# Expert output stores through `y_dram` and the Pool engine's wait before the combine gather

A Trainium2 kernel in raw Bass, reviewed for correctness before it was run.

## The reference

~~~python
import math
import jax, jax.numpy as jnp
from jax import lax
import numpy as np
D_MODEL = 1024
BATCH = 1
SEQ = 512
DEPTH = 2
GRID_W = 64
Q_BLOCK = 128
HEAD_DIM = 64
EPS = 1e-6
A_HEADS = 8
A_KV_HEADS = 2
A_GROUP = A_HEADS // A_KV_HEADS
A_WIDTH = A_HEADS * HEAD_DIM
A_KV_WIDTH = A_KV_HEADS * HEAD_DIM
ROPE_THETA = 10000.0
B_WIDTH = D_MODEL // 2
B_GROUPS = 8
CONV_WIDTH = 31
EVEN_IN = A_WIDTH + 2 * A_KV_WIDTH + 2 * B_WIDTH
EVEN_MIX = A_WIDTH + B_WIDTH
C_HEADS = 8
C_HEAD_DIM = D_MODEL // (2 * C_HEADS)
C_WIDTH = 2 * C_HEADS * C_HEAD_DIM
ODD_IN = 3 * C_WIDTH
REL_BUCKETS = 32
REL_MAX_DIST = 128
MOE_GROUPS = 4
MOE_PER_GROUP = 8
MOE_EXPERTS = MOE_GROUPS * MOE_PER_GROUP
MOE_TOPK = 2
MOE_HIDDEN = 512
MOE_BLOCK = 128
N_EVEN = (DEPTH + 1) // 2
N_ODD = DEPTH // 2
kernel_name = 'hybrid_gqa_conformer_diffattn_hmoe_encoder'
def _rmsnorm(x, g, eps=EPS):
    xf = x.astype(jnp.float32)
    y = xf * lax.rsqrt(jnp.mean(xf * xf, axis=-1, keepdims=True) + eps)
    return (y * g.astype(jnp.float32)).astype(x.dtype)
def _rope_1d(x, pos):
    m = x.shape[-1] // 2
    inv = ROPE_THETA ** (-jnp.arange(m, dtype=jnp.float32) / m)
    ang = pos.astype(jnp.float32)[:, None] * inv[None, :]
    cos = jnp.cos(ang)[:, None, :]
    sin = jnp.sin(ang)[:, None, :]
    xf = x.astype(jnp.float32)
    x1, x2 = xf[..., :m], xf[..., m:]
    return jnp.concatenate([x1 * cos - x2 * sin, x2 * cos + x1 * sin], axis=-1).astype(x.dtype)
def _grid_positions(seq_len):
    rows = seq_len // GRID_W
    r, c = jnp.meshgrid(jnp.arange(rows, dtype=jnp.int32), jnp.arange(GRID_W, dtype=jnp.int32), indexing='ij')
    return r.reshape(-1), c.reshape(-1)
def _axial_rope(x, row, col):
    half = x.shape[-1] // 2
    return jnp.concatenate([_rope_1d(x[..., :half], row), _rope_1d(x[..., half:], col)], axis=-1)
def _t5_bucket(rel):
    nb = REL_BUCKETS // 2
    max_exact = nb // 2
    ret = jnp.where(rel > 0, nb, 0).astype(jnp.int32)
    n = jnp.abs(rel)
    nf = jnp.maximum(n, 1).astype(jnp.float32)
    large = max_exact + (jnp.log(nf / max_exact) / math.log(REL_MAX_DIST / max_exact) * (nb - max_exact)).astype(jnp.int32)
    large = jnp.minimum(large, nb - 1)
    return ret + jnp.where(n < max_exact, n, large)
def _gqa_axial(q, k, v, q_norm, k_norm):
    B, S = q.shape[0], q.shape[1]
    row, col = _grid_positions(S)
    q = _axial_rope(_rmsnorm(q, q_norm), row, col)
    k = _axial_rope(_rmsnorm(k, k_norm), row, col)
    nb = S // Q_BLOCK
    qb = q.reshape(B, nb, Q_BLOCK, A_KV_HEADS, A_GROUP, HEAD_DIM).transpose(1, 0, 3, 4, 2, 5)
    kt = k.transpose(0, 2, 1, 3)
    vt = v.transpose(0, 2, 1, 3)
    scale = HEAD_DIM ** -0.5
    def block(qblk):
        s = jnp.einsum('bkgqd,bksd->bkgqs', qblk, kt, preferred_element_type=jnp.float32) * scale
        p = jax.nn.softmax(s, axis=-1)
        return jnp.einsum('bkgqs,bksd->bkgqd', p.astype(vt.dtype), vt)
    o = lax.map(block, qb)
    return o.transpose(1, 0, 4, 2, 3, 5).reshape(B, S, A_WIDTH)
def _conformer_conv(u, conv_w, conv_b, gn_g, gn_b):
    B, S = u.shape[0], u.shape[1]
    a, gate = jnp.split(u, 2, axis=-1)
    h = a * jax.nn.sigmoid(gate)
    h = lax.conv_general_dilated(h, conv_w[:, None, :].astype(h.dtype), window_strides=(1,),
                                 padding=[(CONV_WIDTH // 2, CONV_WIDTH // 2)],
                                 dimension_numbers=('NWC', 'WIO', 'NWC'),
                                 feature_group_count=B_WIDTH) + conv_b.astype(h.dtype)
    hf = h.reshape(B, S, B_GROUPS, B_WIDTH // B_GROUPS).astype(jnp.float32)
    mu = jnp.mean(hf, axis=-1, keepdims=True)
    var = jnp.mean(jnp.square(hf - mu), axis=-1, keepdims=True)
    hn = ((hf - mu) * lax.rsqrt(var + 1e-5)).reshape(B, S, B_WIDTH)
    hn = hn * gn_g.astype(jnp.float32) + gn_b.astype(jnp.float32)
    return jax.nn.silu(hn).astype(u.dtype)
def _even_mixer(h, w_in, q_norm, k_norm, conv_w, conv_b, gn_g, gn_b, w_out):
    B, S, _ = h.shape
    z = h @ w_in
    q, k, v, u = jnp.split(z, [A_WIDTH, A_WIDTH + A_KV_WIDTH, A_WIDTH + 2 * A_KV_WIDTH], axis=-1)
    ya = _gqa_axial(q.reshape(B, S, A_HEADS, HEAD_DIM), k.reshape(B, S, A_KV_HEADS, HEAD_DIM),
                    v.reshape(B, S, A_KV_HEADS, HEAD_DIM), q_norm, k_norm)
    yb = _conformer_conv(u, conv_w, conv_b, gn_g, gn_b)
    return jnp.concatenate([ya, yb], axis=-1) @ w_out
def _diff_attention(h, w_in, lq1, lk1, lq2, lk2, subln, w_out, rel_bias, layer_idx):
    B, S, _ = h.shape
    z = h @ w_in
    q, k, v = jnp.split(z, 3, axis=-1)
    q = q.reshape(B, S, C_HEADS, 2, C_HEAD_DIM)
    k = k.reshape(B, S, C_HEADS, 2, C_HEAD_DIM)
    v = v.reshape(B, S, C_HEADS, 2 * C_HEAD_DIM)
    lam_init = 0.8 - 0.6 * math.exp(-0.3 * layer_idx)
    lam = (jnp.exp(jnp.sum(lq1.astype(jnp.float32) * lk1.astype(jnp.float32)))
           - jnp.exp(jnp.sum(lq2.astype(jnp.float32) * lk2.astype(jnp.float32))) + lam_init)
    nb = S // Q_BLOCK
    qb = q.reshape(B, nb, Q_BLOCK, C_HEADS, 2, C_HEAD_DIM).transpose(1, 0, 3, 4, 2, 5)
    kt = k.transpose(0, 2, 3, 1, 4)
    vt = v.transpose(0, 2, 1, 3)
    kpos = jnp.arange(S, dtype=jnp.int32)
    scale = C_HEAD_DIM ** -0.5
    def block(args):
        qblk, i = args
        qpos = i * Q_BLOCK + jnp.arange(Q_BLOCK, dtype=jnp.int32)
        bias = rel_bias[_t5_bucket(kpos[None, :] - qpos[:, None])]
        bias = bias.astype(jnp.float32).transpose(2, 0, 1)
        s = jnp.einsum('bhcqd,bhcsd->bhcqs', qblk, kt, preferred_element_type=jnp.float32) * scale
        p = jax.nn.softmax(s + bias[None, :, None], axis=-1)
        a = p[:, :, 0] - lam * p[:, :, 1]
        return jnp.einsum('bhqs,bhsd->bhqd', a.astype(vt.dtype), vt)
    o = lax.map(block, (qb, jnp.arange(nb, dtype=jnp.int32)))
    o = o.transpose(1, 0, 3, 2, 4).reshape(B, S, C_HEADS, 2 * C_HEAD_DIM)
    o = _rmsnorm(o, subln, 1e-5) * (1.0 - lam_init)
    return o.reshape(B, S, C_WIDTH) @ w_out
def _hier_moe(h, w_group, b_group, w_expert, b_expert, w1, w3, w2):
    B, S, D = h.shape
    N = B * S
    xt = h.reshape(N, D)
    pg = jax.nn.softmax((xt @ w_group).astype(jnp.float32) + b_group.astype(jnp.float32), axis=-1)
    g_val, g_idx = lax.top_k(pg, 1)
    g_val, g_idx = g_val[:, 0], g_idx[:, 0]
    el = ((xt @ w_expert).astype(jnp.float32) + b_expert.astype(jnp.float32)).reshape(N, MOE_GROUPS, MOE_PER_GROUP)
    el_g = el[jnp.arange(N), g_idx]
    pe = jax.nn.softmax(el_g, axis=-1)
    e_val, e_idx = lax.top_k(pe, MOE_TOPK)
    gate = g_val[:, None] * e_val / jnp.sum(e_val, axis=-1, keepdims=True)
    expert_id = g_idx[:, None] * MOE_PER_GROUP + e_idx
    A = N * MOE_TOPK
    flat_e = expert_id.reshape(-1).astype(jnp.int32)
    flat_w = gate.reshape(-1)
    flat_tok = jnp.arange(A, dtype=jnp.int32) // MOE_TOPK
    order = jnp.argsort(flat_e)
    se = flat_e[order]
    counts = jnp.bincount(flat_e, length=MOE_EXPERTS).astype(jnp.int32)
    pcounts = (counts + MOE_BLOCK - 1) // MOE_BLOCK * MOE_BLOCK
    starts = jnp.cumsum(counts) - counts
    pends = jnp.cumsum(pcounts)
    pstarts = pends - pcounts
    dest = pstarts[se] + (jnp.arange(A, dtype=jnp.int32) - starts[se])
    P = A + MOE_EXPERTS * MOE_BLOCK
    n_blk = P // MOE_BLOCK
    buf_tok = jnp.full((P,), N, dtype=jnp.int32).at[dest].set(flat_tok[order])
    buf_w = jnp.zeros((P,), dtype=h.dtype).at[dest].set(flat_w[order].astype(h.dtype))
    blk_e = jnp.minimum(jnp.searchsorted(pends, jnp.arange(n_blk, dtype=jnp.int32) * MOE_BLOCK, side='right'),
                        MOE_EXPERTS - 1).astype(jnp.int32)
    xb = xt.at[buf_tok].get(mode='fill', fill_value=0).reshape(n_blk, MOE_BLOCK, D)
    def expert_block(args):
        xblk, e = args
        return (jax.nn.silu(xblk @ w1[e]) * (xblk @ w3[e])) @ w2[e]
    yb = lax.map(expert_block, (xb, blk_e)).reshape(P, D)
    y = jnp.zeros((N, D), dtype=h.dtype).at[buf_tok].add(yb * buf_w[:, None], mode='drop')
    return y.reshape(B, S, D)
def setup_inputs(seed: int = 0) -> dict:
    key = jax.random.key(seed)
    ks = jax.random.split(key, 32)
    f32 = jnp.float32
    def nrm(k, shape, scale):
        return jax.random.normal(k, shape, f32) * scale
    def gain(k, shape):
        return 1.0 + 0.02 * jax.random.normal(k, shape, f32)
    D = D_MODEL
    return {
        'x': jax.random.normal(ks[0], (BATCH, SEQ, D), f32),
        'norm_mix': gain(ks[1], (DEPTH, D)),
        'norm_ffn': gain(ks[2], (DEPTH, D)),
        'norm_final': gain(ks[3], (D,)),
        'ev_w_in': nrm(ks[4], (N_EVEN, D, EVEN_IN), D ** -0.5),
        'ev_q_norm': gain(ks[5], (N_EVEN, HEAD_DIM)),
        'ev_k_norm': gain(ks[6], (N_EVEN, HEAD_DIM)),
        'ev_conv_w': nrm(ks[7], (N_EVEN, CONV_WIDTH, B_WIDTH), CONV_WIDTH ** -0.5),
        'ev_conv_b': nrm(ks[8], (N_EVEN, B_WIDTH), 0.02),
        'ev_gn_g': gain(ks[9], (N_EVEN, B_WIDTH)),
        'ev_gn_b': nrm(ks[10], (N_EVEN, B_WIDTH), 0.02),
        'ev_w_out': nrm(ks[11], (N_EVEN, EVEN_MIX, D), EVEN_MIX ** -0.5),
        'od_w_in': nrm(ks[12], (N_ODD, D, ODD_IN), D ** -0.5),
        'od_lam_q1': nrm(ks[13], (N_ODD, C_HEAD_DIM), 0.1),
        'od_lam_k1': nrm(ks[14], (N_ODD, C_HEAD_DIM), 0.1),
        'od_lam_q2': nrm(ks[15], (N_ODD, C_HEAD_DIM), 0.1),
        'od_lam_k2': nrm(ks[16], (N_ODD, C_HEAD_DIM), 0.1),
        'od_subln': gain(ks[17], (N_ODD, 2 * C_HEAD_DIM)),
        'od_w_out': nrm(ks[18], (N_ODD, C_WIDTH, D), C_WIDTH ** -0.5),
        'rel_bias': nrm(ks[19], (REL_BUCKETS, C_HEADS), 0.5),
        'moe_w_group': nrm(ks[20], (DEPTH, D, MOE_GROUPS), D ** -0.5),
        'moe_b_group': nrm(ks[21], (DEPTH, MOE_GROUPS), 0.01),
        'moe_w_expert': nrm(ks[22], (DEPTH, D, MOE_EXPERTS), D ** -0.5),
        'moe_b_expert': nrm(ks[23], (DEPTH, MOE_EXPERTS), 0.01),
        'moe_w1': nrm(ks[24], (DEPTH, MOE_EXPERTS, D, MOE_HIDDEN), D ** -0.5),
        'moe_w3': nrm(ks[25], (DEPTH, MOE_EXPERTS, D, MOE_HIDDEN), D ** -0.5),
        'moe_w2': nrm(ks[26], (DEPTH, MOE_EXPERTS, MOE_HIDDEN, D), MOE_HIDDEN ** -0.5),
    }
def reference(x, norm_mix, norm_ffn, norm_final, ev_w_in, ev_q_norm, ev_k_norm, ev_conv_w, ev_conv_b,
              ev_gn_g, ev_gn_b, ev_w_out, od_w_in, od_lam_q1, od_lam_k1, od_lam_q2, od_lam_k2, od_subln,
              od_w_out, rel_bias, moe_w_group, moe_b_group, moe_w_expert, moe_b_expert, moe_w1, moe_w3, moe_w2):
    for l in range(DEPTH):
        h = _rmsnorm(x, norm_mix[l])
        if l % 2 == 0:
            j = l // 2
            x = x + _even_mixer(h, ev_w_in[j], ev_q_norm[j], ev_k_norm[j], ev_conv_w[j], ev_conv_b[j],
                                ev_gn_g[j], ev_gn_b[j], ev_w_out[j])
        else:
            j = l // 2
            x = x + _diff_attention(h, od_w_in[j], od_lam_q1[j], od_lam_k1[j], od_lam_q2[j], od_lam_k2[j],
                                    od_subln[j], od_w_out[j], rel_bias, l)
        h = _rmsnorm(x, norm_ffn[l])
        x = x + _hier_moe(h, moe_w_group[l], moe_b_group[l], moe_w_expert[l], moe_b_expert[l],
                          moe_w1[l], moe_w3[l], moe_w2[l])
    return _rmsnorm(x, norm_final)
_drawn_inputs = setup_inputs
def setup_inputs(seed=0):
    import zlib
    import numpy as np
    out = dict(_drawn_inputs(seed))
    spreads = {}
    factors = {'norm_final': 9.07,
     'ev_q_norm': 5.047,
     'ev_k_norm': 4.614,
     'moe_b_group': 15.189,
     'od_subln': 3.725,
     'moe_b_expert': 2.721}
    for name, (base, spread) in spreads.items():
        noise = np.random.default_rng([zlib.crc32(name.encode()), seed]).standard_normal(out[name].shape)
        drawn = base * np.exp(spread * noise) if base else spread * noise
        out[name] = __import__('jax').numpy.asarray(drawn.astype(out[name].dtype))
    for name, factor in factors.items():
        out[name] = (out[name] * factor).astype(out[name].dtype)
    return out
~~~

## The kernel before

This version failed with a data race:

~~~text
RaceCondition: Single-core race (core 0)
READ(y_dram0) without proper synchronization with prior op WRITE(y_dram0) that updates s_yst_0 to 2705, but this READ only waited on s_yst_0 >= 2689. Both are SDMA packets (numbered per (queue, engine) ring, over the whole run, in the order their producers registered them): prior is packets on HWDGE queue of Activation (qActDynamicHW) engines 0,1,2,3,4,5,6,7,8,9,10,11,12,13,14,15 (#168 on engine 0); current is packet #49 on SWDGE queue 0 (qPoolDynamic) engine 8: different DMA queues, and nothing but a waited semaphore orders packets across queues. Remedy: wait the earlier DMA's semaphore befor [cut]
Prior Instruction I-5112 : ACT DMACopy out=[dt.float32@y_dram0_set:R[Activation_tmp_5110][[1024, 32], [1, 256]], R64[Activation_bcreg1_lo:Activation_bcreg1_hi]] in=[dt.float32@ysb_64_set:[[256, 32], [1, 256]], R64[Activation_bcreg1_lo:Activation_bcreg1_hi]] queue=qActDynamicHW mode=Copy oob_is_err=True cce_op=AluOpType.bypass single_packet=False ant_dge_precooked=True  update:S[s_yst_0]+=16
Current Instruction I-7291 :  PL DMACopy out=[dt.float32@YG_72_set:[[8192, 128], [1, 1024]]] in=[dt.float32@y_dram0_set:[[1024, 2048], [1, 1024]], dt.uint32@sloti_132_set:[[8, 128], [1, 1]], R[Pool_last_index_7289]] queue=qPoolDynamic mode=Copy oob_is_err=True cce_op=AluOpType.bypass single_packet=False ant_dge_precooked=False  update:S[s_yg_0]+=16
~~~

Parts that the change does not touch are left out, as marked.

~~~python
import math
P = 128
T, D = 512, 1024
TT, KD = T // P, D // P
DEPTH = 2
HD = 64
A_HEADS, A_KV = 8, 2
A_HEADS_PER_KV = A_HEADS // A_KV
CONV_W = 31
C_HEADS = 8
NG, NPG, NE = 4, 8, 32
FH = 512
FK = FH // P
HH = FH // 2
SLOT = 32
NTHR = T // SLOT - 1
NBLK = NE + 2 * T // SLOT
RING = 3
LAM_INIT = 0.8 - 0.6 * math.exp(-0.3 * 1)
NB_L0, NB_L1 = 6, 8
REL = 1024
RB_W = T + 3 * P
C_COLS = {}
# ... lines 24 to 29 left out
C_W = _at
P_COLS = {}
# ... lines 32 to 37 left out
P_W = _at
def build(nc, x, consts, params, bucket, norm_final, ev_w_in, ev_w_out, od_w_in, od_w_out, w1, w3, w2, out):
# ... lines 40 to 44 left out
    ALU, ACT, AX = mybir.AluOpType, mybir.ActivationFunctionType, mybir.AxisListType.X
    ctx = ExitStack()
    with ctx:
# ... lines 48 to 61 left out
        KB = 1024
        ctx.enter_context(nc.sbuf_tensor("arena", [P, (nc.sbuf_usable_end - base) // 4 - 64], F32))
# ... lines 64 to 70 left out
        X = keep.take("X", [P, TT, D])
        CT = keep.take("CT", [P, C_W])
        PR = keep.take("PR", [P, P_W])
# ... lines 74 to 83 left out
        HN = rows.take("HN", [P, TT, D])
        PT = Region(rows_at, 16 * KB).take("PT", [P, 2, TT, T])
# ... lines 86 to 102 left out
        YG = Region(ring_at + 96 * KB, 32 * KB).take("YG", [P, 2 * TT, D])
# ... lines 104 to 161 left out
        OH = sm.take("OH", [P, TT, 2, NE])
# ... lines 163 to 178 left out
        BB = ctx.enter_context(nc.psum_tensor("bank", [P, 8, 512], F32))
        B = [BB[:, i, :] for i in range(8)]
        hn_dram = [nc.dram_tensor(f"hn_dram{l}", (T, D), F32, kind="Internal").ap() for l in range(DEPTH)]
        y_dram = [nc.dram_tensor(f"y_dram{l}", (NBLK * SLOT, D), F32, kind="Internal").ap() for l in range(DEPTH)]
        line_dram = nc.dram_tensor("line_dram", (8, REL), F32, kind="Internal").ap()
        def sem(name):
            return ctx.enter_context(nc.semaphore(name))
# ... lines 186 to 222 left out
        s_w2 = [[sem(f"s_w2_{l}_{s}") for s in range(RING)] for l in range(DEPTH)]
        s_icol, s_xg, s_xtr, s_xT, s_g1, s_sg, s_h, s_htr, s_hT, s_g2, s_yev, s_yst = (
            sems2(n) for n in ("s_icol", "s_xg", "s_xtr", "s_xT", "s_g1", "s_sg", "s_h", "s_htr", "s_hT", "s_g2", "s_yev", "s_yst"))
        s_mv = sems2("s_mv")
        s_yg = [sem(f"s_yg_{j}") for j in range(2 * TT)]
# ... lines 228 to 236 left out
        FEATURE_MAJOR = {1, 2, 3, 6, 7, 8, 9}
# ... lines 238 to 310 left out
        def _(sp):
# ... lines 312 to 327 left out
            for l in range(DEPTH):
# ... lines 329 to 337 left out
                else:
                    tot = sp.snap(sp.value_load(blkI[0:1, NE:NE + 1], min_val=NE, max_val=NBLK))
                    sp.wait_ge(s_g2[0], tot)
                    for G in range(NB_L0, NB_L0 + NB_L1 - 1):
                        load_group(sp, G)
# ... lines 343 to 380 left out
                for e in range(NE // RING * RING, NE):
                    refill(e % RING, e)
            tot = sp.snap(sp.value_load(blkI[0:1, NE:NE + 1], min_val=NE, max_val=NBLK))
            sp.wait_ge(s_g2[1], tot)
            sp.dma_start(gfin[:, :], norm_final.rearrange("(a d) -> a d", a=1).broadcast_to([P, D])).then_inc(s_gfin, 16)
            sp.wait_ge(s_out, 16 * TT)
        @block.tensor
        def _(pe):
# ... lines 389 to 399 left out
            def mixer0():
# ... lines 401 to 434 left out
                N = A_HEADS // 2 * TT
# ... lines 436 to 482 left out
            def mixer1():
# ... lines 484 to 504 left out
                N = C_HEADS * TT
# ... lines 506 to 608 left out
        def _(act):
# ... lines 610 to 637 left out
            def mixer0():
# ... lines 639 to 680 left out
                N = A_HEADS // 2 * TT
# ... lines 682 to 710 left out
            def mixer1():
# ... lines 712 to 727 left out
                N = C_HEADS * TT
# ... lines 729 to 786 left out
            def experts(l):
                act.wait_ge(s_bst, 2 * l + 2)
                tot = act.snap(act.value_load(blkI[0:1, NE:NE + 1], min_val=NE, max_val=NBLK))
                act.activation(r4[:, 11, :], r4[:, 4, :], ACT.Copy).then_inc(s_yev[l], 1)
                act.activation(r4[:, 10, :], r4[:, 4, :], ACT.Copy).then_inc(s_yst[l], 1)
                y = y_dram[l].rearrange("(b s) d -> b s d", s=SLOT)
                with act.Fori(0, tot) as b:
                    act.wait_ge(s_g1[l], b + 1)
                    act.activation(sgate[2 * SLOT:P, :], B[1][0:2 * SLOT, 0:HH], ACT.Silu).then_inc(s_sg[l], 1)
                    act.wait_ge(s_htr[l], b + 1)
                    act.activation(hT[:, :, :, :].rearrange("p a c s -> p (a c s)"), B[2][:, 0:4 * SLOT], ACT.Copy).then_inc(s_hT[l], 1)
                    act.wait_ge(s_g2[l], b + 1)
                    act.wait_ge(s_yst[l], 64 * b + 1)
                    act.activation(ysb[:, :], B[3][:, 0:256], ACT.Copy).then_inc(s_yev[l], 1)
                    act.wait_ge(s_yev[l], b + 2)
                    for m in range(4):
                        act.dma_start(y[bass.ds(b, 1), :, m * 256:m * 256 + 256].rearrange("b s n -> (b s) n"),
                                      ysb[m * SLOT:m * SLOT + SLOT, :]).then_inc(s_yst[l], 16)
            for l in range(DEPTH):
                (mixer0, mixer1)[l]()
# ... lines 807 to 813 left out
        def _(dve):
# ... lines 815 to 846 left out
            def add_residual(l, half):
                G = (4, 12)[l] + half
# ... lines 849 to 853 left out
            def mixer0():
# ... lines 855 to 895 left out
                N = A_HEADS // 2 * TT
# ... lines 897 to 928 left out
            def mixer1():
# ... lines 930 to 938 left out
                N = C_HEADS * TT
# ... lines 940 to 966 left out
                    h, qt = n // TT, n % TT
                    if qt == 0:
                        dve.wait_ge(s_wb[h % 2], 16 * (h // 2 + 1))
                    for m in range(2):
                        dve.wait_ge(s_s[1], 2 * n + m + 1)
                        if n >= 2:
                            dve.wait_ge(s_pn[1], n - 1)
                        o = RB_W - 1 - (TT - 1 - qt) * P
                        stop = o - T if o >= T else None
                        dve.tensor_tensor_reduce(out=Pm[:, n % 2, m, :], in0=B[2 * m + n % 2][:, :], in1=Wb[:, h % 2, o:stop:-1],
                                                 scale=1.0, scalar=-3.0e38, op0=ALU.add, op1=ALU.max,
                                                 accum_out=mx[:, 2 * n + m:2 * n + m + 1]).then_inc(s_mx[1], 1)
                    dve.wait_ge(s_mx[1], 2 * n + 2)
                    dve.tensor_scalar(nmx[:, 2 * n:2 * n + 2], mx[:, 2 * n:2 * n + 2], -1.0, None, ALU.mult).then_inc(s_nmx[1], 1)
                    if n >= 1:
                        difference(n - 1)
                    heads(n)
                difference(N - 1)
                for n in range(N, N + 13):
                    if n == N + 4:
                        splits(12, ks=range(4))
                    heads(n)
                splits(12, ks=range(4, KD))
                splits(13)
                add_residual(1, 0)
                add_residual(1, 1)
            def router(l):
                i = 2 * l + 1
                normalise(i)
                dve.wait_ge(s_y0, 32)
                for k in range(0, KD, 2):
                    dve.wait_ge(s_htps, KD * i + k + 1)
                    dve.tensor_scalar(hTf[:, k, :], B[k][:, :], par("nffn")[:, l * KD + k:l * KD + k + 1], None, ALU.mult
                                      ).then_inc(s_hfd, 1)
                step = [0]
                s_v = s_mv[l]
                def count(ins):
                    step[0] += 1
                    ins.then_inc(s_v, 1)
                def link(ins):
                    step[0] += 1
                    ins.then_inc(s_v, 1)
                    dve.wait_ge(s_v, step[0])
                link(dve.memset(g8[:, :, :], -3.0e38))
                dve.wait_ge(s_lgtr, l + 1)
                lgp = B[1][:, 0:TT * 64].rearrange("p (t n) -> p t n", t=TT)[:, :, 0:NG + NE]
                br = par("br").rearrange("p (l n) -> p l n", l=DEPTH)[:, l, :].unsqueeze(1).broadcast_to([P, TT, NG + NE])
                link(dve.tensor_tensor(lg[:, :, :], lgp, br, ALU.add))
                link(dve.tensor_copy(g8[:, :, 0:NG], lg[:, :, 0:NG]))
                for t in range(TT):
                    (link if t == TT - 1 else count)(dve.max(gm[:, t, :], g8[:, t, :]))
                for t in range(TT):
                    (link if t == TT - 1 else count)(dve.max_index(gi[:, t, :], gm[:, t, :], g8[:, t, :]))
                gf = r4[:, 0, :]
                link(dve.tensor_copy(gf, gi[:, :, 0]))
                dve.tensor_tensor(g8[:, :, 0:NG], lg[:, :, 0:NG], gm[:, :, 0:1].broadcast_to([P, TT, NG]), ALU.subtract
                                  ).then_inc(s_rt, 1)
                it = cst("iota")
                link(dve.tensor_tensor(ohg[:, :, :], it[:, 0:NG].unsqueeze(1).broadcast_to([P, TT, NG]), bcast(gf, NG), ALU.is_equal))
                for t in range(TT):
                    (link if t == TT - 1 else count)(dve.tensor_tensor(elw[:, t, :, :], lg[:, t, NG:NG + NE].rearrange("p (g e) -> p g e", g=NG),
                                           bcast(ohg[:, t, :], NPG), ALU.mult))
                for t in range(TT):
                    (link if t == TT - 1 else count)(dve.tensor_reduce(elg[:, t, :], elw[:, t, :, :].rearrange("p g e -> p e g"), AX, ALU.add))
                for t in range(TT):
                    (link if t == TT - 1 else count)(dve.max(em[:, t, :], elg[:, t, :]))
                for t in range(TT):
                    (link if t == TT - 1 else count)(dve.max_index(ei[:, t, :], em[:, t, :], elg[:, t, :]))
                link(dve.tensor_copy(eid[:, :, :], ei[:, :, 0:2]))
                dve.tensor_tensor(r4[:, 4, :], em[:, :, 1], em[:, :, 0], ALU.subtract).then_inc(s_rt, 1)
                link(dve.scalar_tensor_tensor(out=eid[:, :, :], in0=bcast(gf, 2), scalar=float(NPG), in1=eid[:, :, :],
                                              op0=ALU.mult, op1=ALU.add))
                for j in range(2):
                    (link if j else count)(dve.tensor_tensor(OH[:, :, j, :], it[:, 0:NE].unsqueeze(1).broadcast_to([P, TT, NE]),
                                           bcast(eid[:, :, j], NE), ALU.is_equal))
                dve.tensor_tensor(Mb[:, :, :], OH[:, :, 0, :], OH[:, :, 1, :], ALU.add).then_inc(s_M, 1)
                dve.wait_ge(s_gexp, 2 * l + 1)
                link(dve.tensor_reduce(r4[:, 1, :], r4[:, 8:12, :].rearrange("p a b -> p (a b)").rearrange("p (t g) -> p t g", t=TT), AX, ALU.add))
                link(dve.reciprocal(r4[:, 2, :], r4[:, 1, :]))
                dve.wait_ge(s_gexp, 2 * l + 2)
                link(dve.tensor_scalar(r4[:, 6, :], r4[:, 5, :], 1.0, None, ALU.add))
                link(dve.reciprocal(r4[:, 7, :], r4[:, 6, :]))
                link(dve.tensor_tensor(wgt[:, :, 0], r4[:, 7, :], r4[:, 2, :], ALU.mult))
                link(dve.tensor_tensor(wgt[:, :, 1], wgt[:, :, 0], r4[:, 5, :], ALU.mult))
                dve.wait_ge(s_rank, l + 1)
                rp = B[2][:, 0:TT * NE].rearrange("p (t e) -> p t e", t=TT)
                for j in range(2):
                    (link if j else count)(dve.tensor_tensor(pk[:, :, j, :], OH[:, :, j, :], rp, ALU.mult))
                link(dve.tensor_reduce(rk[:, 0, :], pk[:, :, :, :].rearrange("p t j e -> p (t j) e"), AX, ALU.add))
                dve.wait_ge(s_cnt, 2 * l + 1)
                link(dve.tensor_copy(nbk[:, 0:1], B[3][0:NE, 0:1]))
                link(dve.tensor_tensor(nbk[:, 1:1 + NTHR], nbk[:, 0:1].broadcast_to([NE, NTHR]), cst("thr")[0:NE, :], ALU.is_gt))
                link(dve.tensor_reduce(nbk[:, NTHR + 1:NTHR + 2], nbk[:, 1:1 + NTHR], AX, ALU.add))
                link(dve.tensor_scalar(nbk[:, NTHR + 2:NTHR + 3], nbk[:, NTHR + 1:NTHR + 2], 1.0, None, ALU.add))
                dve.tensor_copy(nbb[:, :], nbk[:, NTHR + 2:NTHR + 3].broadcast_to([NE, P])).then_inc(s_nb, 1)
                dve.wait_ge(s_cnt, 2 * l + 2)
                dve.tensor_copy(blkI[:, :], B[4][0:1, 0:NE + 1]).then_inc(s_bst, 1)
                dve.tensor_copy(blkf[:, :], B[4][:, 0:NE + 1]).then_inc(s_bst, 1)
                dve.wait_ge(s_bst, 2 * l + 2)
                link(dve.tensor_tensor(thrm[:, :, :], bcast(rk[:, 0, :], NTHR), cst("thr").unsqueeze(1).broadcast_to([P, 8, NTHR]), ALU.is_ge))
                link(dve.tensor_reduce(rk[:, 1, :], thrm[:, :, :], AX, ALU.add))
                bs = blkf[:, 0:NE].unsqueeze(1).broadcast_to([P, 8, NE])
                link(dve.tensor_tensor(pk[:, :, :, :].rearrange("p t j e -> p (t j) e"), OH[:, :, :, :].rearrange("p t j e -> p (t j) e"), bs, ALU.mult))
                link(dve.tensor_reduce(rk[:, 2, :], pk[:, :, :, :].rearrange("p t j e -> p (t j) e"), AX, ALU.add))
                link(dve.tensor_tensor(rk[:, 3, :], rk[:, 2, :], rk[:, 1, :], ALU.add))
                link(dve.scalar_tensor_tensor(out=rk[:, 4, :], in0=rk[:, 1, :], scalar=-float(SLOT), in1=rk[:, 0, :],
                                              op0=ALU.mult, op1=ALU.add))
                link(dve.scalar_tensor_tensor(out=rk[:, 5, :], in0=rk[:, 3, :], scalar=float(SLOT), in1=rk[:, 4, :],
                                              op0=ALU.mult, op1=ALU.add))
                link(dve.tensor_copy(sloti[:, :], rk[:, 5, :]))
                dve.tensor_tensor(slotsel[:, :, :], it[:, 0:SLOT].unsqueeze(1).broadcast_to([P, 8, SLOT]), bcast(rk[:, 4, :], SLOT), ALU.is_equal)
                link(dve.tensor_tensor(blksel[:, :, :], it[:, 0:NBLK + 1].unsqueeze(1).broadcast_to([P, 8, NBLK + 1]), bcast(rk[:, 3, :], NBLK + 1), ALU.is_equal))
                for t in range(TT):
                    last = dve.tensor_scalar(blksel[:, 2 * t:2 * t + 2, :], blksel[:, 2 * t:2 * t + 2, :], cst("tok")[:, t:t + 1], None, ALU.mult)
                    if t < TT - 1:
                        count(last)
                last.then_inc(s_sel, 1)
                dve.wait_ge(s_idx, l + 1)
                dve.tensor_copy(idxI[:, :], B[5][0:SLOT, 0:NBLK + 1]).then_inc(s_tabs, 1)
                dve.wait_ge(s_hnst, 16 * l + 16)
                link(dve.memset(xg2[SLOT:2 * SLOT, 0:P], 0.0))
                link(dve.memset(xg2[2 * SLOT:P, 0:P], 0.0))
                link(dve.memset(hh2[2 * SLOT:P, 0:P], 0.0))
                dve.memset(r4[:, 3, :], 0.0).then_inc(s_xT[l], 1)
            def experts(l):
                tot = dve.snap(dve.value_load(blkI[0:1, NE:NE + 1], min_val=NE, max_val=NBLK))
                gain = bcast(par("nffn")[:, l * KD:l * KD + KD], SLOT)
                def rows():
                    dve.tensor_tensor(xT[:, :, :], B[0][:, 0:KD * SLOT].rearrange("p (k s) -> p k s", k=KD), gain, ALU.mult).then_inc(s_xT[l], 1)
                dve.wait_ge(s_xtr[l], 1)
                rows()
                with dve.Fori(0, tot) as b:
                    dve.wait_ge(s_sg[l], b + 1)
                    dve.tensor_tensor(hh[:, :].rearrange("q (a p) -> q a p", a=2), B[1][2 * SLOT:P, 0:HH].rearrange("q (p a) -> q a p", a=2),
                                      sgate[2 * SLOT:P, :].rearrange("q (p a) -> q a p", a=2), ALU.mult).then_inc(s_h[l], 1)
                    dve.wait_ge(s_xtr[l], b + 2)
                    rows()
            def combine(l):
                for t in range(TT):
                    for j in range(2):
                        dve.wait_ge(s_yg[2 * t + j], 16 * (l + 1))
                        if j:
                            dve.wait_ge(s_mo[l], 2 * t + 1)
                        dve.scalar_tensor_tensor(out=X[:, t, :], in0=YG[:, 2 * t + j, :], scalar=wgt[:, t, j:j + 1], in1=X[:, t, :],
                                                 op0=ALU.mult, op1=ALU.add).then_inc(s_mo[l], 1)
            for l in range(DEPTH):
                (mixer0, mixer1)[l]()
                router(l)
                experts(l)
                combine(l)
            dve.wait_ge(s_rstd, 5)
            dve.wait_ge(s_gfin, 16)
            for t in range(TT):
                dve.scalar_tensor_tensor(out=HN[:, t, :], in0=X[:, t, :], scalar=stats[:, 8 + t:9 + t], in1=gfin[:, :],
                                         op0=ALU.mult, op1=ALU.mult).then_inc(s_hn, 1)
        @block.gpsimd
        def _(pool):
            pool.memset(hpad[:, :, :], 0.0).then_inc(s_zero0, 1)
            pool.memset(zeros[:, :], 0.0).then_inc(s_zero0, 1)
            pool.wait_ge(s_const, 32)
            for j, g in enumerate(("qn", "kn")):
                pool.tensor_tensor(gc[:, j, :, :], cst("ropec").rearrange("p (t d) -> p t d", t=TT),
                                   par(g).unsqueeze(1).broadcast_to([P, TT, HD]), ALU.mult).then_inc(s_tab, 1)
                sv = cst("ropes").rearrange("p (t h two s) -> p t h two s", t=TT, two=2, s=16)
                ov = gs[:, j, :, :].rearrange("p t (h two s) -> p t h two s", two=2, s=16)
                gv = swapped_halves(par(g))
                for o in range(2):
                    pool.tensor_tensor(ov[:, :, :, o, :], sv[:, :, :, o, :], gv[:, :, 1 - o, :].unsqueeze(1).broadcast_to([P, TT, 2, 16]),
                                       ALU.mult).then_inc(s_tab2, 1)
            pool.tensor_tensor(Wd[:, :, :, :].rearrange("p j w c -> p (j w) c"), bcast(par("convw"), 32),
                               cst("dia32").unsqueeze(1).broadcast_to([P, 4 * CONV_W, 32]), ALU.mult).then_inc(s_wd, 1)
            pool.wait_ge(s_zn, 1)
            pool.wait_ge(s_tab2, 4)
            for t in range(TT):
                for j, (a, n) in enumerate(((0, A_HEADS), (A_HEADS, A_KV))):
                    src = zqk[:, t, a * HD:(a + n) * HD].rearrange("p (h g two s) -> p h g two s", g=2, two=2, s=16)
                    dst = ropetmp[:, t, a * HD:(a + n) * HD].rearrange("p (h g two s) -> p h g two s", g=2, two=2, s=16)
                    tab = gs[:, j, t, :].rearrange("p (g two s) -> p g two s", two=2, s=16)
                    for o in range(2):
                        last = pool.tensor_tensor(dst[:, :, :, o, :], src[:, :, :, 1 - o, :],
                                                  tab[:, :, o, :].unsqueeze(1).broadcast_to([P, n, 2, 16]), ALU.mult)
            last.then_inc(s_r2, 1)
            pool.wait_ge(s_zero0, 2)
            for l in range(DEPTH):
                pool.dma_start(y_dram[l][NE * SLOT:NBLK * SLOT, :].rearrange("(p a) (h n) -> p (a h) n", p=P, n=T),
                               zeros[:, :].unsqueeze(1).broadcast_to([P, (NBLK - NE) * SLOT // P * D // T, T])).then_inc(s_y0, 16)
            def experts(l):
                pool.wait_ge(s_hn, (2 * l + 2) * TT)
                pool.dma_start(hn_dram[l].rearrange("(t p) d -> p t d", p=P), HN[:, :, :]).then_inc(s_hnst, 16)
                pool.wait_ge(s_tabs, l + 1)
                tot = pool.snap(pool.value_load(blkI[0:1, NE:NE + 1], min_val=NE, max_val=NBLK))
                pool.wait_ge(s_hnst, 16 * l + 16)
                more = pool.snap(tot + 1)
                with pool.Fori(0, more) as b:
                    pool.wait_ge(s_xT[l], b + 1)
                    pool.tensor_copy(icol[:, :], idxI[:, bass.ds(b, 1)]).then_inc(s_icol[l], 1)
                    pool.wait_ge(s_hnst, 16 * l + 16)
                    pool.wait_ge(s_icol[l], b + 1)
                    pool.indirect_dma_start(out=xg2[0:SLOT, :], out_offset=None, in_=hn_dram[l],
                                            in_offset=bass.IndirectOffsetOnAxis(ap=icol[:, :], axis=0)).then_inc(s_xg[l], 16)
                pool.wait_ge(s_yst[l], 32 * tot + 1)
                pool.tensor_tensor(passed[:, :], CT[:, 0:1], CT[:, 0:1], ALU.mult).then_inc(s_all, 1)
                pool.wait_ge(s_all, l + 1)
                pool.wait_ge(s_y0, 32)
                for j in range(2 * TT):
                    pool.indirect_dma_start(out=YG[:, j, :], out_offset=None, in_=y_dram[l],
                                            in_offset=bass.IndirectOffsetOnAxis(ap=sloti[:, j:j + 1], axis=0)).then_inc(s_yg[j], 16)
            experts(0)
            pool.wait_ge(s_rstd, 3)
            pool.memset(kz1[:, :, :, :], 0.0).then_inc(s_kzz, 1)
            pool.wait_ge(s_gfree[0], 4 * 4)
            pool.wait_ge(s_gfree[1], 4 * 4)
            pool.wait_ge(s_kzz, 1)
            for h in range(C_HEADS):
                if h >= 2:
                    pool.wait_ge(s_s[1], 8 * (h - 1))
                for m in range(2):
                    pool.tensor_copy(kz1[m * HD:m * HD + HD, h % 2, m, :], kT1[m * HD:m * HD + HD, h, :]).then_inc(s_kz, 1)
            experts(1)
def shape_constants():
    import numpy as np
    c = np.zeros((P, C_W), np.float32)
    def put(name, value):
        a, w = C_COLS[name]
        c[:, a:a + w] = value
    p = np.arange(P)
    put("ident", np.eye(P))
    put("blk64", (p[:, None] // 64 == p[None, :] // 64) / 64.0)
    put("mean128", 1.0 / P)
    put("tri", p[:, None] < p[None, :])
    put("ones", 1.0)
    put("triexp", p[:, None] < np.arange(NE + 1)[None, :])
    put("thr", SLOT * (1.0 + np.arange(NTHR)))
    put("iota", np.arange(NBLK + 1))
    put("dia32", p[:, None] % 32 == np.arange(32)[None, :])
    put("tok", p[:, None] + P * np.arange(TT)[None, :])
    put("eps6", 1e-6)
    put("eps5", 1e-5)
    tok = np.arange(T)
    inv = 10000.0 ** (-np.arange(16) / 16.0)
    ang = np.concatenate([np.tile((tok // 64)[:, None] * inv, 2), np.tile((tok % 64)[:, None] * inv, 2)], axis=1)
    sign = np.tile(np.repeat([-1.0, 1.0], 16), 2)
    put("ropec", np.cos(ang).reshape(TT, P, HD).transpose(1, 0, 2).reshape(P, -1))
    put("ropes", (np.sin(ang) * sign).reshape(TT, P, HD).transpose(1, 0, 2).reshape(P, -1))
    rel = np.arange(REL) - (T - 1)
    n = np.abs(rel)
    f = np.float32
    large = 8 + (np.log(np.maximum(n, 1).astype(f) / f(8)) / f(math.log(128 / 8)) * f(8)).astype(np.int32)
    bucket = np.where(rel > 0, 16, 0) + np.where(n < 8, n, np.minimum(large, 15))
    onehot = (np.arange(32)[:, None] == bucket[None, :]).astype(np.float32)
    return c, np.ascontiguousarray(onehot[:, ::-1])
def pack_params(d):
    import numpy as np
    pr = np.zeros((P, P_W), np.float32)
    def put(name, value, rows=P):
        a, w = P_COLS[name]
        pr[:rows, a:a + w] = value
    put("nmix", d["norm_mix"].reshape(2, KD, P).transpose(2, 0, 1).reshape(P, -1))
    put("nffn", d["norm_ffn"].reshape(2, P, KD).transpose(1, 0, 2).reshape(P, -1))
    put("qn", d["ev_q_norm"][0][None])
    put("kn", d["ev_k_norm"][0][None])
    put("convw", d["ev_conv_w"][0].reshape(CONV_W, 4, 4, 32).transpose(1, 3, 2, 0).reshape(P, -1))
    for n, k in (("convb", "ev_conv_b"), ("gng", "ev_gn_g"), ("gnb", "ev_gn_b")):
        put(n, d[k][0].reshape(4, P).T)
    put("subln", d["od_subln"][0][:, None])
    put("lam", np.concatenate([d[k][0] for k in ("od_lam_q1", "od_lam_k1", "od_lam_q2", "od_lam_k2")])[None])
    put("relb", d["rel_bias"], 32)
    wr = np.concatenate([d["moe_w_group"], d["moe_w_expert"]], axis=2)
    put("wr", wr.reshape(2, P, KD, NG + NE).transpose(1, 0, 2, 3).reshape(P, -1))
    put("br", np.concatenate([d["moe_b_group"], d["moe_b_expert"]], axis=1).reshape(1, -1))
    return pr
def kernel(**inputs):
    import numpy as np
    import concourse.bacc as bacc
    from concourse import mybir
    from concourse.bass_utils import run_bass_kernel_spmd
    d = {k: np.ascontiguousarray(v) for k, v in inputs.items()}
    consts, onehot = shape_constants()
    arrays = {"in_x": d["x"], "in_consts": consts, "in_params": pack_params(d), "in_bucket": onehot,
              "in_norm_final": d["norm_final"], "in_ev_w_in": d["ev_w_in"], "in_ev_w_out": d["ev_w_out"],
              "in_od_w_in": d["od_w_in"], "in_od_w_out": d["od_w_out"],
              "in_w1": d["moe_w1"], "in_w3": d["moe_w3"], "in_w2": d["moe_w2"]}
    nc = bacc.Bacc("TRN2", target_bir_lowering=False, num_devices=1)
    args = [nc.dram_tensor(n, a.shape, mybir.dt.from_np(a.dtype), kind="ExternalInput").ap() for n, a in arrays.items()]
    args.append(nc.dram_tensor("out_dram", (1, T, D), mybir.dt.float32, kind="ExternalOutput").ap())
    build(nc, *args)
    r = run_bass_kernel_spmd(nc, [arrays], core_ids=[0])
    return r.results[0]["out_dram"]
~~~

## The change

Each expert block's second matmul result is copied from PSUM into `ysb` as four 32-row groups of 256 columns, and ScalarE stores it to `y_dram` with four DMAs per block. The Pool engine then gathers two rows per token from `y_dram` into `YG` for the weighted combine. The change makes Pool wait for the full count of those stores, 64 per block plus the one seed increment, so that every row has landed before the gather reads it.

~~~diff
--- before.py
+++ after.py
@@ -1163,9 +1163,9 @@
                     pool.wait_ge(s_hnst, 16 * l + 16)
                     pool.wait_ge(s_icol[l], b + 1)
                     pool.indirect_dma_start(out=xg2[0:SLOT, :], out_offset=None, in_=hn_dram[l],
                                             in_offset=bass.IndirectOffsetOnAxis(ap=icol[:, :], axis=0)).then_inc(s_xg[l], 16)
-                pool.wait_ge(s_yst[l], 32 * tot + 1)
+                pool.wait_ge(s_yst[l], 64 * tot + 1)
                 pool.tensor_tensor(passed[:, :], CT[:, 0:1], CT[:, 0:1], ALU.mult).then_inc(s_all, 1)
                 pool.wait_ge(s_all, l + 1)
                 pool.wait_ge(s_y0, 32)
                 for j in range(2 * TT):
~~~

## The check

The check is the build for the chip, then a run in the instruction-level simulator with its race detector on. The run must end, and the outputs must be finite and agree with the reference within bounds. The ways it can end:

A. it passes
B. a data race: two accesses to the same memory (SBUF, PSUM or DRAM) that nothing orders, a PSUM bank conflict among them
C. a semaphore race: a wait that different increments can meet, or an increment or clear that is not ordered with a wait and can change what the wait sees
D. deadlock or hang: instructions wait on each other for ever, whether the build finds the cycle, the simulator stops, or the run times out
E. NaN or inf turns up in an output or on the way
F. wrong values: finite, but they differ from the reference by more than the check allows
G. a read of memory that was never written or still holds another tile's data, or an access out of bounds
H. the build refuses the kernel: no space, an operand or instruction that the hardware rules do not allow, or a check of the builder such as low-precision accumulation
I. the chip stops the program with an error

## The review, before the run

**Store count against the changed wait (highest risk).** `s_yst[l]` has two visible sources.
- The seed is `act.activation(r4[:, 10, :], ...).then_inc(s_yst[l], 1)`.
- Each trip adds `for m in range(4): ... .then_inc(s_yst[l], 16)`, which is 64.
- After `tot` trips the value is exactly 64·tot + 1. That equals the new `pool.wait_ge(s_yst[l], 64 * tot + 1)`, so the wait is reachable and no store can be missing when it passes.
- The old 32·tot + 1 counted two stores per block.

**The earlier race message.** 2689 = 64·42 + 1 is the value ScalarE itself waits for in trip 42. 2705 is that value plus the trip's first store. Pool seems to have known 2689 only indirectly, through `s_xT`, `s_xtr` and probably PE's use of `s_yev`. This is consistent with `tot` = 44, where the old wait was 1409 and the new one is 2817. The new wait covers the reported store and all later ones.

**Deadlock.** Pool waits only after its loop of `tot + 1` gathers has been issued. ScalarE's last trip needs PE, DVE and the weight loads on SP. None of them visibly needs Pool past that loop, so the longer wait closes no cycle.

**`ysb` reuse.** Within a layer, `act.wait_ge(s_yst[l], 64 * b + 1)` requires all earlier stores before the overwrite. `act.wait_ge(s_yev[l], b + 2)` orders the copy before its stores (seed 1 plus b + 1 copies). Across layers, the last stores of layer 0 reach Pool by the new wait, then DVE by `s_yg` and `s_mo`. ScalarE's layer 1 work depends on the combined `X`, though its waits are in omitted lines.

**`y_dram` coverage.** Four 256-column pieces make 1024 columns. Each expert gets at least one block (`nbk` adds 1.0), so blocks 0..31 are always written. Rows 1024..2047 are zero-filled first: 8 rows per partition times 2 halves is 16 pieces of 512, matching the broadcast. Pool waits `s_y0` for 32, the total of both fills. No unwritten row is read.

**`YG` over the weight ring.** `YG` starts at `ring_at + 96 * KB`. Its first write follows the last `s_yst`, which follows the last `s_g2`, so PE's reads of those weights are finished. SP starts the next layer's loads at `s_g2[0] >= tot`. Their destinations are omitted; they must stay out of the 32 KiB of `YG` until the combine ends. The edit does not alter this.

**Gather and combine.** `sloti` is finished before `s_tabs`. Each `s_yg[j]` has one DMA per layer and is awaited at `16 * (l + 1)`. The second add into `X[:, t, :]` waits `s_mo` for 2t + 1. These counts are right.

**Index bounds.** `idxI` has NBLK + 1 = 65 columns and Pool's last `b` is `tot`, at most 64. The largest wait value is 4097, with the same expression form as before.

**Layout.** `hh` is written as `q (a p) -> q a p` from inputs split as `q (p a) -> q a p`, and `hT` is `p a c s` with 4·32 = 128 columns, so hidden index f = 256c + 2p + a. `ysb` group m goes to columns 256m..256m+255. This agrees if the omitted second matmul writes group m to partitions 32m..32m+31 of `B[3]`. Per the Trainium skill's PSUM page, accumulation bits are cleared per bank and quadrant, so four such groups in one bank do not disturb one another.

**Least trusted place.** The omitted PE expert code and the `w2` view for four column groups. The earlier run stopped before any values were compared, and layer 1 may not have been exercised. The visible copy and store code fits the four-group layout.

Chances: A 77%, B 8%, C 2%, D 2%, E 1%, F 7%, G 1%, H 1%, I 1%.

Forecast: A.

## The result

The version passed the check. It also gave the right result on a Trainium2 chip.

## Why

**The store count.** `s_yst[l]` receives 1 from the seed `act.activation(r4[:, 10, :], r4[:, 4, :], ACT.Copy).then_inc(s_yst[l], 1)`. Each trip of ScalarE's loop then issues `for m in range(4):` stores, each ending in `.then_inc(s_yst[l], 16)`. That is 64 per trip and 64·tot + 1 after `tot` trips, which is exactly what `pool.wait_ge(s_yst[l], 64 * tot + 1)` asks for. The total is reached only when every increment has arrived, so all stores have landed before the first gather from `y_dram[l]`. The semaphore is separate for each layer, so nothing carries over.

**What the earlier run decides.** The failing version differs only in this line, which read `32 * tot + 1`. The message sets a store on ScalarE's queue that raises `s_yst_0` to 2705 against a gather on the Pool queue that was sure of 2689 only. Since 2689 = 64·42 + 1, the store is the first of trip 42. A direct old wait of 2689 would need `tot` = 84, above NBLK = 64, so the 2689 reached Pool indirectly.

A visible path exists. Pool's last trip waits `s_xT` for tot + 1, which is reached by `rows()` in DVE's trip tot − 2. That trip waited `s_sg` for tot − 1, so ScalarE had already passed trip tot − 3 and its wait `act.wait_ge(s_yst[l], 64 * b + 1)`. This alone fits `tot` = 45. The new wait does not depend on this figure.

**Small slips (not run).** `64 * tot` could be met with one engine's increment of the last store still missing, because the seed fills in for it. `48 * tot + 1` would leave stores of the late trips uncovered. `64 * tot + 17` would never be met, and Pool would hang.

**Reuse of `ysb`.** `act.wait_ge(s_yst[l], 64 * b + 1)` comes before the copy and holds until all earlier stores have finished reading. `act.wait_ge(s_yev[l], b + 2)` holds the stores until the copy of the same trip has completed: one seed plus b + 1 copies. Had the loop wait counted two stores per trip, the copy could have overwritten `ysb` during a store.

**Zero fill against stores.** Blocks 32 and above are first zeroed by Pool on its own DMA queue, and ScalarE may later store over them. `dve.wait_ge(s_y0, 32)` in `router` covers both fills. It precedes the `s_bst` increments in DVE's order, and ScalarE's `experts` begins with `act.wait_ge(s_bst, 2 * l + 2)`. Fill therefore precedes store, and Pool's own `pool.wait_ge(s_y0, 32)` orders the fill before the gather.

**`YG` over the weight ring.** The first write to `YG` follows the last store, which follows the last `s_g2` of the layer. PE's reads of that layer's expert weights are then over, if `s_g2` is raised by the second matmul as its use suggests.

**Not settled.** The exact `tot`, the PE code that fills `B[3]`, and the destinations of the next layer's loads are not shown. The pass says that they agree with the visible lines for these inputs. It does not say by which lines.

## On a chip

The detector judges the order of accesses, while a chip adds real DMA timing. The DMA page of the Trainium skill says that the ordering a kernel author has between dependent DMAs is a wait for the first one's completion semaphore at its full count, and the new wait in the code is of that kind. This version also gave the right result on a Trainium2 chip; block counts other than those of the inputs used are not run.

## The review in hindsight

The forecast was right. The deciding step was the count: "After `tot` trips the value is exactly 64·tot + 1", set against four stores per trip and one seed. It closed the race and the hang together, since the wait is neither short nor out of reach.

Two places were thinner than they looked. The reading of the old message as "consistent with `tot` = 44" rested on "probably PE's use of `s_yev`", which is omitted code. The visible chain through `s_xT` and `s_sg` gives 45 by itself, so the figures 1409 and 2817 do not follow from it. Nothing in the forecast hung on them.

Under "`y_dram` coverage" the review checked that no unwritten row is read. It called the rows "zero-filled first" but did not show that the zero fill precedes ScalarE's stores to the same rows. `dve.wait_ge(s_y0, 32)` in `router`, followed by `s_bst`, shows that it does.

## What to carry to other kernels

When the number of DMAs in a loop changes, find every wait on their semaphore, on every engine, and recompute it as seed plus increments per trip times trips. Here ScalarE's own wait counted 64 per trip while Pool's still counted 32, and the detector reported the gather. A final wait should equal the full total: a smaller number does not say that the last stores have landed, and a larger one is never met unless something else raises the semaphore. When a race message names a value that the direct wait cannot produce, look for the indirect path that does.
